# A change to a kernel

A Trainium2 kernel in Tile. Each change is traced through the code before it is run; then its result is given, and at the end why.

## The inputs

From the reference program:

~~~python
D_MODEL = 1024
BATCH = 1
SEQ = 512
DEPTH = 2
GRID_W = 64
CTX_LEN = 256
N_BRANCH = 4
BRANCH_W = D_MODEL // 2
CONV_W = 3
MLSTM_HEADS = 4
MLSTM_HD = BRANCH_W // MLSTM_HEADS
MLSTM_CHUNK = 64
POOL_WINDOWS = (2, 4, 8, 16)
POOL_GW = BRANCH_W // len(POOL_WINDOWS)
ATT_HEAD_DIM = 64
ATT_Q_HEADS = BRANCH_W // ATT_HEAD_DIM
ATT_KV_HEADS = 2
ATT_WINDOW = 128
ATT_BLOCK = 128
ROPE_BASE = 10000.0
SC_W = BRANCH_W
D_FF = 2816
EPS = 1e-6
SPLITS = (BRANCH_W, BRANCH_W, BRANCH_W, BRANCH_W, 4 * MLSTM_HEADS,
          BRANCH_W,
          ATT_Q_HEADS * ATT_HEAD_DIM, ATT_KV_HEADS * ATT_HEAD_DIM, ATT_KV_HEADS * ATT_HEAD_DIM,
          SC_W, SC_W, SC_W,
          N_BRANCH * D_MODEL)
IN_WIDTH = sum(SPLITS)
kernel_name = 'hybrid_mlstm_pool_swa_conv_diffusion_block'
_drawn_inputs = setup_inputs
def setup_inputs(seed: int = 0) -> dict:
    key = jax.random.key(seed)
    ks = jax.random.split(key, 20)
    D = D_MODEL
    nrm = lambda k, shape, s: jax.random.normal(k, shape, jnp.float32) * s
    x = nrm(ks[0], (BATCH, SEQ, D), 1.0)
    c = nrm(ks[1], (BATCH, D), 1.0)
    ctx = nrm(ks[2], (BATCH, CTX_LEN, D), 1.0)
    c_ctx = nrm(ks[3], (D,), 1.0)
    w_mod = nrm(ks[4], (DEPTH, D, 6 * D), 0.5 * D ** -0.5)
    b_mod = nrm(ks[5], (DEPTH, 6 * D), 0.01)
    norm_g = 1.0 + nrm(ks[6], (DEPTH, 4, D), 0.05)
    w_in = nrm(ks[7], (DEPTH, D, IN_WIDTH), D ** -0.5)
    mlstm_qk_conv = nrm(ks[8], (DEPTH, CONV_W, 2 * BRANCH_W), CONV_W ** -0.5)
    in_bias = nrm(ks[9], (DEPTH, 2, MLSTM_HEADS), 0.1)
    f_bias = jnp.linspace(3.0, 6.0, MLSTM_HEADS)[None, None] + nrm(ks[10], (DEPTH, 2, MLSTM_HEADS), 0.1)
    mlstm_gate_bias = jnp.concatenate([in_bias, f_bias], axis=1)
    pool_w = nrm(ks[11], (DEPTH, len(POOL_WINDOWS), POOL_GW, POOL_GW), POOL_GW ** -0.5)
    pool_scale = 1.0 + nrm(ks[12], (DEPTH, BRANCH_W), 0.05)
    attn_sink = nrm(ks[13], (DEPTH, ATT_Q_HEADS), 0.5)
    sconv_w = nrm(ks[14], (DEPTH, CONV_W, SC_W), CONV_W ** -0.5)
    w_branch = nrm(ks[15], (DEPTH, N_BRANCH, BRANCH_W, D), BRANCH_W ** -0.5)
    w_out = nrm(ks[16], (DEPTH, D, D), D ** -0.5)
    ffn_up = nrm(ks[17], (DEPTH, D, 2 * D_FF), D ** -0.5)
    ffn_conv = nrm(ks[18], (DEPTH, CONV_W, 2 * D_FF), CONV_W ** -0.5)
    ffn_down = nrm(ks[19], (DEPTH, D_FF, D), D_FF ** -0.5)
    return {'x': x, 'c': c, 'ctx': ctx, 'c_ctx': c_ctx, 'w_mod': w_mod, 'b_mod': b_mod, 'norm_g': norm_g,
            'w_in': w_in, 'mlstm_qk_conv': mlstm_qk_conv, 'mlstm_gate_bias': mlstm_gate_bias,
            'pool_w': pool_w, 'pool_scale': pool_scale, 'attn_sink': attn_sink, 'sconv_w': sconv_w,
            'w_branch': w_branch, 'w_out': w_out, 'ffn_up': ffn_up, 'ffn_conv': ffn_conv, 'ffn_down': ffn_down}
def setup_inputs(seed=0):
    import zlib
    import numpy as np
    out = dict(_drawn_inputs(seed))
    spreads = {}
    factors = {}
    for name, (base, spread) in spreads.items():
        noise = np.random.default_rng([zlib.crc32(name.encode()), seed]).standard_normal(out[name].shape)
        drawn = base * np.exp(spread * noise) if base else spread * noise
        out[name] = jnp.asarray(drawn.astype(out[name].dtype))
    for name, factor in factors.items():
        out[name] = (out[name] * factor).astype(out[name].dtype)
    return out
~~~

## The kernel

This version passes the check below. Parts that the changes do not touch are left out, as marked.

~~~python
import math
from itertools import cycle
from contextlib import ExitStack
import concourse.bass as bass
import concourse.tile as tile
from concourse import mybir
from concourse.bass import ds, ts
from concourse._compat import with_exitstack
F32 = mybir.dt.float32
F32R = mybir.dt.float32r
AF = mybir.ActivationFunctionType
ALU = mybir.AluOpType
AX = mybir.AxisListType
PSUM = bass.MemoryType.PSUM
P = 128
ARENA = 121 * 256
RATE_GATES = (1, 1.2)
RATE_MOD = 0.25
FIRST_GATES = (9, 18)
GATE_STOPS = (8, 16)
KV_CUT = (512, 256)
EDGES = ((0, 3, 6, 9, 12, 15, 17, 22), (0, 4, 8, 12, 15, 18, 22))
DOWN_ROWS = (5, 4)
DOWN_AHEAD = (2, 1)
D = 1024
KC = 8
TX = 512
TC = 256
T = 768
NT = 6
HM = 4
DFF = 2816
NF = DFF // P
EPS = 1e-6
O_Q, O_K, O_V, O_O, O_G, O_P = 0, 512, 1024, 1536, 2048, 2064
O_AQ, O_AK, O_AV = 2576, 3088, 3216
O_S9, O_S10, O_S11, O_BG = 3344, 3856, 4368, 4880
@with_exitstack
def block_kernel(
    ctx: ExitStack,
    tc: tile.TileContext,
    x,
    c,
    ctx_in,
    c_ctx,
    w_mod,
    b_mod,
    norm_g,
    w_in,
    qk_conv,
    gate_bias,
    pool_w,
    pool_scale,
    attn_sink,
# ... lines 55 to 66 left out
):
    nc = tc.nc
    PE, ACT, DVE, POOL = nc.tensor, nc.scalar, nc.vector, nc.gpsimd
    uid = [0]
    def nm(s):
        uid[0] += 1
        return f"{s}_{uid[0]}"
    def pool(name, side):
        return tc.alloc_tile_pool(name=nm(name), bufs=1, side=side)
    def t(p, shape, tag, dt=F32, bufs=1):
        return p.tile(shape, dt, tag=tag, name=nm(tag), bufs=bufs)
    class Arena:
        def __init__(self, base, words):
            self.base = base
            self.free = [[0, words, 0]]
            self.clock = 0
        def take(self, n, top=False):
            n = (n + 7) // 8 * 8
            if top:
# ... lines 86 to 90 left out
                return off, n
            best = None
            runs, i = [], 0
            while i < len(self.free):
                k = i
                while k + 1 < len(self.free) and self.free[k][0] + self.free[k][1] == self.free[k + 1][0]:
                    k += 1
                runs.append((i, k, sum(f[1] for f in self.free[i : k + 1])))
                i = k + 1
            for i0, k0, run in runs:
                for i in range(i0, k0 + 1):
                    size, age = 0, 0
                    for k in range(i, k0 + 1):
                        size += self.free[k][1]
                        age = max(age, self.free[k][2])
                        if size >= n:
                            inside = self.free[i][0] > self.free[i0][0]
                            key = (inside, run > n, run, age)
                            if best is None or key < best[0]:
                                best = (key, i, k)
                            break
            if best is None:
                raise MemoryError(f"arena: {n} of {sum(f[1] for f in self.free)} words")
            _, i, k = best
            off = self.free[i][0]
            end = off + n
            rest = [[max(f[0], end), f[0] + f[1] - max(f[0], end), f[2]] for f in self.free[i : k + 1]]
            self.free[i : k + 1] = [f for f in rest if f[1] > 0]
            return off, n
        def give(self, off, n):
            self.clock += 1
            self.free.append([off, n, self.clock])
            self.free.sort()
    class Pool:
        def __init__(self, top=False):
            self.tags = {}
            self.top = top
        def tile(self, shape, dt, tag, name=None, bufs=1):
            n = math.prod(shape[1:])
            slots = self.tags.setdefault(tag, [])
            if len(slots) < bufs:
                s = arena.take(n, self.top)
            else:
                s = slots.pop(0)
                assert s[1] >= n, tag
            slots.append(s)
            return at(name, shape, dt, arena.base + 4 * s[0])
        def place(self, tag):
            return arena.base + 4 * self.tags[tag][-1][0]
        def release(self, *tags):
            for tg in tags or list(self.tags):
                for s in self.tags.pop(tg):
                    arena.give(*s)
    RAW, WH = 5, 3
    words = 2 * KC * T + (RAW + WH) * 1024 + ARENA
    nc.alloc_sbuf_tensor("slab", [P, words], F32)
    base = nc.sbuf_base - 4 * words
    perm = pool("perm", "left")
    def at(name, shape, dt, off):
        return nc.alloc_sbuf_tensor_at(nm(name), shape, dt, offset=off).ap()
    UH = at("UH", [P, KC, T], F32R, base)
    UL = at("UL", [P, KC, T], F32R, base + 4 * KC * T)
    ring = base + 8 * KC * T
    arena = Arena(ring + 4096 * (RAW + WH), ARENA)
    slots = {
        "raw": [ring + 4096 * i for i in range(RAW)],
        "wh": [ring + 4096 * (RAW + i) for i in range(WH)],
    }
    def slot(kind):
        s = slots[kind].pop(0)
        slots[kind].append(s)
        return s
    def more_slots(raw):
        for _ in range(raw):
            slots["raw"].append(arena.base + 4 * arena.take(1024)[0])
    ps_ = {"mm": 2, "b2": 1, "b1": 2, "pool": tc.alloc_tile_pool(name="psum", bufs=1, space=PSUM)}
    def pst(tag, w):
        return ps_["pool"].tile([P, w], F32, tag=tag, name=nm(tag), bufs=ps_[tag])
    def mm():
        return pst("mm", 1024)
    def b2():
        return pst("b2", 1024)
    def b1():
        return pst("b1", 512)
    def small(tag, n, bufs):
        return perm.tile([P, n], F32, tag=tag, name=nm(tag), bufs=bufs)
    crow = t(perm, [16, P], "crow")
    nc.sync.dma_start(crow[0:8, :], c.rearrange("o (k q) -> (o k) q", q=P))
    nc.scalar.dma_start(crow[8:16, :], c_ctx.rearrange("(k q) -> k q", q=P))
    ident = t(perm, [P, P], "ident")
    nc.scalar.dma_start(ident, k_ident)
    mhalf = t(perm, [P, 1], "mhalf")
    POOL.memset(mhalf, -0.5)
    sel = t(perm, [P, 2, 2], "sel")
    POOL.memset(sel, 0.0)
    POOL.memset(sel[:, 0, 0:1], 1.0)
    POOL.memset(sel[:, 1, 1:2], 1.0)
    selr = t(perm, [P, 2, 2], "selr", F32R)
    ACT.copy(selr, sel)
    lnc = t(perm, [P, 1], "lnc")
    POOL.memset(lnc, -0.5 * math.log(P) - 2.0 * math.log(2.0))
    one = t(perm, [P, 1], "one")
    POOL.memset(one, 1.0)
    warm = t(perm, [P, 1], "warm")
    ACT.activation(warm, one, AF.Tanh)
# ... lines 196 to 201 left out
    DVE.scalar_tensor_tensor(cth, cth, 1.0, cc, op0=ALU.add, op1=ALU.mult)
    sc = t(perm, [P, KC, 2], "sc")
    DVE.tensor_scalar(sc.rearrange("p k v -> p v k"), cth, 0.5, None, op0=ALU.mult)
    gates_d = [tc.dram_tile([32, P, T if i == 0 else TX], F32, name=f"gates{i}") for i in range(2)]
    gdram = tc.dram_tile([2, 2, 2, D], F32, name="gdram")
    x1d = tc.dram_tile([T, D], F32, name="x1d")
    x2d = tc.dram_tile([T, D], F32, name="x2d")
    rows_d = [tc.dram_tile([8, 1544], F32, name=f"rows{i}") for i in range(2)]
    low = [POOL]
    def split(raw):
        raw, off = raw
        h = at("wh", [P, 1024], F32R, slot("wh"))
        lo = at("wl", [P, 1024], F32R, off)
        ACT.copy(h, raw)
        low[0].tensor_sub(lo, raw, h.bitcast(F32))
        return h, lo
    def load(src, k):
        off = slot("raw")
        raw = at("raw", [P, 1024], F32, off)
        nc.sync.dma_start(raw.rearrange("p (k c) -> p k c", k=k), src)
        return raw, off
    ahead = {}
    def wcols(l, w, col):
        if (l, col) in ahead and w.tensor.name == w_in.tensor.name:
            return ahead.pop((l, col))
        return split(load(w[:, col : col + P].rearrange("(k p) c -> p k c", p=P), KC))
    def umap(part, q):
        a, b = {0: (0, TX), 1: (TX, T), None: (0, T)}[part]
        return [(UL if q else UH)[:, k, a:b] for k in range(KC)]
    def spans(hx, hc, cut=TX):
        return ([(0, c0, c0 + cut) for c0 in range(0, TX, cut)] if hx else []) + ([(1, TX, T)] if hc else [])
    def even(hc):
        return [(None, 0, T // 2), (None, T // 2, T)] if hc else [(0, 0, TX)]
    def wide(ps, hc):
        return ps[:, TX - T // 2 : TX + T // 2] if hc else ps
# ... lines 237 to 250 left out
    def proj(*args):
        for _ in proj_steps(*args):
            pass
    def fm_steps(wts, ps, sps, stops=(), parts=1):
        u = [{sp[0]: umap(sp[0], q) for sp in sps} for q in range(2)]
        return proj_steps(ps, *wts, u[0], u[1], KC, lambda i: i * P, sps, stops, parts)
    def fm(l, w, col, hc, place=mm):
        wts = wcols(l, w, col)
        ps = wide(place(), hc)
        for _ in fm_steps(wts, ps, even(hc)):
            pass
        return ps
    def fms(l, w, cols, cut, on, mid):
# ... lines 264 to 267 left out
        for i, sp in enumerate(sps):
# ... lines 269 to 271 left out
            for wt, ps, (col, hc) in zip(wts, pss, cols):
                if sp[0] == 1 and not hc:
                    continue
                for _ in fm_steps(wt, ps, [sp], range(0, 24, 4), 2 if l == 0 and col < 4880 else 1):
                    if n >= on:
                        next(mid, None)
                n += 1
        return pss
    def params(l, q):
        prow = perm.tile([P, P], F32, tag="prow", name=nm("prow"), bufs=1)
# ... lines 282 to 288 left out
        pc = perm.tile([P, 120], F32, tag="pcol", name=nm("pcol"), bufs=2)
        DVE.tensor_copy(pc, ps[:, 0:120])
        sk = perm.tile([P, 8], F32, tag="sink", name=nm("sink"), bufs=2)
        q.dma_start(sk, attn_sink[l].partition_broadcast(P))
        return pc, sk
    def conv_params(l):
        fc = perm.tile([P, 132], F32, tag="fcol", name=nm("fcol"), bufs=2)
        fr = ffn_conv[l].rearrange("n (k q) -> (n k) q", q=P)
        for i in range(2):
            fro = perm.tile([66, P], F32, tag="prow", name=nm("frow"), bufs=1)
            nc.sync.dma_start(fro, fr[66 * i : 66 * (i + 1), :])
            ps = b1()
            PE.transpose(ps[:, 0:66], fro, ident[0:66, 0:66])
            DVE.tensor_copy(fc[:, 66 * i : 66 * (i + 1)], ps[:, 0:66])
        return fc
    pcs = {}
    halves = (slice(0, D // 2), slice(D // 2, D))
    mods = [perm.tile([P, 6, KC, 2], F32, tag="mod", name=nm("mod"), bufs=2) for _ in range(2)]
    def mod_finish(l, ch, row, md, ks=slice(0, KC)):
        pc = pcs[l][0]
        ps = b1()
        for k in range(KC)[ks]:
# ... lines 311 to 314 left out
            )
        mc = mods[l][:, ch, ks]
        shape = [P, len(range(KC)[ks]), 2]
        DVE.tensor_tensor(
            mc,
            ps[:, 0:16].rearrange("p (k v) -> p k v", v=2)[:, ks],
            pc[:, ch * 8 : ch * 8 + 8][:, ks].unsqueeze(2).to_broadcast(shape),
            op=ALU.add,
        )
        if ch in (1, 4):
            g = pc[:, 48 + (0 if ch == 1 else 16) :][:, 0:8][:, ks]
            DVE.scalar_tensor_tensor(mc, mc, 1.0, g.unsqueeze(2).to_broadcast(shape), op0=ALU.add, op1=ALU.mult)
        elif ch in (2, 5):
            g = pc[:, 48 + (8 if ch == 2 else 24) :][:, 0:8]
            gc = md.tile([P, 2, KC], F32, tag="gc", name=nm("gc"), bufs=1)
            DVE.tensor_tensor(
# ... lines 331 to 334 left out
            gr = md.tile([16, P], F32, tag="gr", name=nm("gr"), bufs=1)
            DVE.tensor_copy(gr, ps2[0:16, 0:P])
            nc.sync.dma_start(gdram[l, ch // 3].rearrange("v (k q) -> (v k) q", q=P), gr)
    def mod_dve(l, ch, md):
        vs = (0, 1) if (l == 0 or ch < 2) else (0,)
        row = []
        for hf in range(2):
            acc = {v: md.tile([P, 512], F32, tag=f"macc{v}", name=nm("macc"), bufs=1) for v in vs}
            for k2 in range(4):
                mr = md.tile([P, 2, 512], F32, tag="mraw", name=nm("mraw"), bufs=2)
                nc.sync.dma_start(
                    mr,
                    w_mod[l, k2 * 256 : (k2 + 1) * 256, ch * D + hf * 512 : ch * D + (hf + 1) * 512].rearrange(
                        "(k p) c -> p k c", p=P
                    ),
                )
                for kk in range(2):
                    k = 2 * k2 + kk
                    for v in vs:
                        if k == 0:
                            DVE.tensor_scalar(acc[v], mr[:, kk], sc[:, k, v : v + 1], None, op0=ALU.mult)
                        else:
                            DVE.scalar_tensor_tensor(
                                acc[v], mr[:, kk], sc[:, k, v : v + 1], acc[v], op0=ALU.mult, op1=ALU.add
                            )
                if k2 == 1:
                    yield
            ps = b1()
            hi = at("mh", [P, 2, 512], F32R, md.place("mraw"))
            for i, v in enumerate(vs):
                lo = at("ml", [P, 512], F32R, md.place(f"macc{v}"))
                ACT.copy(hi[:, v], acc[v])
                low[0].tensor_sub(lo, acc[v], hi[:, v].bitcast(F32))
                for m in (hi[:, v], lo):
                    PE.matmul(
                        ps[0:2, :],
                        lhsT=selr[:, v, :],
                        rhs=m,
                        start=i == 0 and m is not lo,
                        stop=i == len(vs) - 1 and m is lo,
                    )
            r = md.tile([2, 512], F32, tag="mrow", name=nm("mrow"), bufs=2)
            ACT.copy(r, ps[0:2, :])
            row.append(r)
            yield
        mod_finish(l, ch, row, md)
    def mod_load(tag, ch, hf, k2, md):
        mr = md.tile([P, 2, 512], F32, tag=tag, name=nm(tag), bufs=4)
        nc.sync.dma_start(
            mr,
            w_mod[0, k2 * 256 : (k2 + 1) * 256, ch * D + hf * 512 : ch * D + (hf + 1) * 512].rearrange(
                "(k p) c -> p k c", p=P
            ),
        )
        return mr
    def mod_row(ch, hf, ps, md):
        r = md.tile([2, 512], F32, tag=f"row{ch}", name=nm("mrow"), bufs=2)
        ACT.copy(r, ps[0:2, :])
        mod_finish(0, ch, {hf: r}, md, slice(4 * hf, 4 * hf + 4))
    def mod_first(ch, hf, md):
        acc = [md.tile([P, 512], F32, tag=f"macc{v}", name=nm("macc"), bufs=1) for v in range(2)]
        for k2 in range(4):
            mr = mod_load("mraw", ch, hf, k2, md)
            for kk in range(2):
                k = 2 * k2 + kk
                for v in range(2):
                    if k == 0:
                        DVE.tensor_scalar(acc[v], mr[:, kk], sc[:, k, v : v + 1], None, op0=ALU.mult)
                    else:
                        DVE.scalar_tensor_tensor(
# ... lines 405 to 408 left out
        for v in range(2):
            PE.matmul(ps[0:2, :], lhsT=sel[:, v, :], rhs=acc[v], start=v == 0, stop=v == 1)
        mod_row(ch, hf, ps, md)
        yield
    def mod_pe(ch, hf, md):
        ps = b1()
        for k2 in range(4):
            mr = mod_load("praw", ch, hf, k2, md)
            for kk in range(2):
                k = 2 * k2 + kk
                PE.matmul(ps[0:2, :], lhsT=sc[:, k, :], rhs=mr[:, kk], start=k == 0, stop=k == KC - 1)
            yield
        mod_row(ch, hf, ps, md)
    def square(np_, ss, src):
        sq = np_.tile([P, D // 2], F32, tag="sq", name=nm("sq"), bufs=2)
        ACT.activation(sq, src, AF.Square, scale=D**-0.5, accum_out=ss)
    def rstd(s0, s1):
        ms = small("ms", 1, 6)
        POOL.tensor_scalar(ms, s0, s1, EPS, op0=ALU.add, op1=ALU.add)
        r = small("rs", 1, 6)
        POOL.tensor_tensor(r, ms, mhalf, op=ALU.pow)
        return r
    def to_u(np_, l, which, j0, xns, ks=range(KC)):
# ... lines 432 to 435 left out
        for k in ks:
# ... lines 437 to 439 left out
            tt = np_.tile([P, n], F32, tag="tt", name=nm("tt"), bufs=3)
# ... lines 441 to 446 left out
    def gains(np_, l, which, hc):
        gs = []
        for part in range(2 if hc else 1):
            g = np_.tile([P, D], F32, tag=f"gt{part}", name=nm("gt"), bufs=1)
            nc.sync.dma_start(g, gdram[l, which, part].partition_broadcast(P))
            gs.append(g)
        return gs
    def residual(np_, gs, j, y, src, v, dst, last):
        xr = np_.tile([P, D], F32, tag="xr", name=nm("xr"), bufs=2)
# ... lines 456 to 460 left out
        r = rstd(s0[:, 0:1], s0[:, 1:2])
        s1 = None if last else small("ss", 2, 8)
        for i, h in enumerate(halves):
            DVE.scalar_tensor_tensor(xr[:, h], v[:, h], r, xr[:, h], op0=ALU.mult, op1=ALU.add)
            if not last:
                square(np_, s1[:, i : i + 1], xr[:, h])
        nc.sync.dma_start(dst, xr)
        if not last:
            r = rstd(s1[:, 0:1], s1[:, 1:2])
            ACT.activation(v[:, halves[0]], xr[:, halves[0]], AF.Copy, scale=r)
            DVE.tensor_scalar(v[:, halves[1]], xr[:, halves[1]], r, None, op0=ALU.mult)
    def dwconv(dst, src, w, hc):
        n = T if hc else TX
        ACT.activation(dst[:, 0:n], src[:, 0:n], AF.Copy, scale=w[1])
        for a, b in ((0, TX),) + (((TX, T),) if hc else ()):
            DVE.scalar_tensor_tensor(
                dst[:, a + 1 : b], src[:, a : b - 1], w[0], dst[:, a + 1 : b], op0=ALU.mult, op1=ALU.add
            )
            DVE.scalar_tensor_tensor(
                dst[:, a : b - 1], src[:, a + 1 : b], w[2], dst[:, a : b - 1], op0=ALU.mult, op1=ALU.add
            )
    def gate_prep(l, gp, cols):
# ... lines 483 to 485 left out
        gl = t(gp, [P, KC, 100], "gl", F32R)
        POOL.memset(gh.bitcast(F32), 0.0)
        POOL.memset(gl.bitcast(F32), 0.0)
        brow = t(gp, [1, 100], "brow")
        POOL.memset(brow, 0.0)
        ones = t(gp, [1, 256], "ones")
        POOL.memset(ones, 1.0)
        for i, q in enumerate((0, 2, 1, 3)):
            s = graw[:, :, 4 * q : 4 * q + 4]
# ... lines 495 to 509 left out
        R = 36
        def row(tag, n=T):
            return gp.tile([R, n], F32, tag=tag, name=nm(tag), bufs=1)
        ig, lf = row("ig"), row("lf")
        for dst, p0 in ((ig, 0), (lf, 64)):
            POOL.memset(dst, 0.0)
            DVE.tensor_copy(dst[0:4, 0:TC], ps[32 * (p0 > 0) : 32 * (p0 > 0) + 4, TX:T])
            DVE.tensor_copy(dst[0:4, TC:T], ps[32 * (p0 > 0) : 32 * (p0 > 0) + 4, 0:TX])
# ... lines 518 to 522 left out
        DVE.scalar_tensor_tensor(lf, lf, 0.0, t1, op0=ALU.min, op1=ALU.subtract)
        m = row("m")
        DVE.tensor_tensor_scan(m, lf, ig, 0.0, op0=ALU.add, op1=ALU.max)
        keep = row("t1")
        POOL.memset(keep, 1.0)
        POOL.memset(keep[:, 0:T:P], 0.0)
        b = row("b")
        DVE.tensor_tensor_scan(b, keep, lf, 0.0, op0=ALU.mult, op1=ALU.add)
# ... lines 531 to 534 left out
        mp = row("mp", NT)
        POOL.memset(mp[:, 0:1], 0.0)
        DVE.tensor_copy(mp[:, 1:NT], m[:, P - 1 : T - 1 : P])
        stg = row("stg", 1544)
        dcy = row("dcy", 8)
        POOL.memset(dcy, 0.0)
        DVE.tensor_tensor(dcy[:, 0:NT], rr[:, P - 1 : T : P], mp, op=ALU.add)
        ACT.activation(stg[:, 1536:1544], dcy, AF.Exp)
        def natural(dst, src, fn):
            fn(dst[0:4, TX:T], src[0:4, 0:TC], lnc[0:4])
            fn(dst[0:4, 0:TX], src[0:4, TC:T], lnc[0:4])
            fn(dst[32:36, 0:T][:, ::-1], src[32:36, 0:T], lnc[32:36])
        POOL.memset(stg[:, 0:1536], 0.0)
        natural(stg[:, 0:T], rr, lambda o, i, b: DVE.tensor_copy(o, i))
        v3 = lambda a: a.rearrange("p (c t) -> p c t", t=P)
        t2 = row("ig")
        DVE.tensor_tensor(v3(t2), v3(rr), mp.unsqueeze(2).to_broadcast([R, NT, P]), op=ALU.add)
# ... lines 552 to 555 left out
        for i in range(3):
            n_ = row(f"nat{i}")
            POOL.memset(n_, 0.0)
            nat.append(n_)
        natural(nat[0], cs, lambda o, i, b: DVE.tensor_scalar(o, i, b, None, op0=ALU.add))
        t3 = row("lf")
        DVE.tensor_tensor(
# ... lines 563 to 575 left out
    def att_prep(l, ap):
        rope = t(ap, [P, 2, TX], "rope")
        mask = t(ap, [P, 768], "mask")
        nc.scalar.dma_start(rope, k_rope)
        (nc.sync if l == 0 else nc.scalar).dma_start(mask, k_mask)
        kh = [t(ap, [P, T], f"kh{g}", F32R) for g in range(2)]
        kl = [t(ap, [P, T], f"kl{g}", F32R) for g in range(2)]
        vv = t(ap, [P, NT, 2, P], "vv", F32R)
        return rope, mask, kh, kl, vv
    def attention(l, ap, pools, kept, ys, pc, sk, mid):
        hc = l == 0
        rope, mask, kh, kl, vv = kept
        def roped(ps, hcx):
            n = T if hcx else TX
            q = ap.tile([P, T], F32, tag="qraw", name=nm("qraw"), bufs=2)
            ACT.copy(q[:, 0:n], ps[:, 0:n])
            pr = b1()
            PE.matmul(pr, lhsT=rotm, rhs=q[:, 0:TX], start=True, stop=True)
            tmp = ap.tile([P, TX], F32, tag="rtmp", name=nm("rtmp"), bufs=1)
            DVE.tensor_mul(tmp, pr, rope[:, 1])
            DVE.tensor_mul(q[:, 0:TX], q[:, 0:TX], rope[:, 0])
            DVE.tensor_add(q[:, 0:TX], q[:, 0:TX], tmp)
            return q
        psk, psv, *psq = fms(l, w_in[l], ((O_AK, True), (O_AV, True), (O_AQ, hc)), KV_CUT[l], 0, mid)
# ... lines 600 to 607 left out
        v = ap.tile([P, T], F32, tag="qraw", name=nm("qraw"), bufs=2)
# ... lines 609 to 616 left out
        yield
        bp = pools[0]
        av_part = iter(())
        for jq in range(4):
            q = roped(psq.pop() if psq else fm(l, w_in[l], O_AQ + jq * P, hc), hc)
            n = T if hc else TX
            X = bp.tile([P, 2, T], F32R, tag="X", name=nm("X"), bufs=2)
# ... lines 624 to 630 left out
            for i in range(6 if hc else 4):
                pt = bp.tile([P, 2, 648], F32, tag="pt", name=nm("pt"), bufs=2)
# ... lines 633 to 643 left out
                for hd in range(2):
# ... lines 645 to 669 left out
                    if hd:
                        DVE.reciprocal(den, den)
                        for q in range(2):
                            DVE.tensor_scalar(pt[:, q, 0:w], pt[:, q, 0:w], den[:, q : q + 1], None, op0=ALU.mult)
                    if next(av_part, 0) is None:
                        yield
                def finish(i=i, jq=jq, g=g, kts=kts, pt=pt):
                    av = b1()
                    last = None
                    def times(k0, kk, ph, pl):
                        for r in (ph, pl):
                            for a, kt in enumerate(kk):
                                PE.matmul(
                                    av[:, 0:256],
                                    lhsT=vv[:, kt, g, :],
                                    rhs=r[:, a * 256 : a * 256 + 256],
                                    start=k0 + a == 0 and r is ph,
                                    stop=k0 + a == len(kts) - 1 and r is pl,
                                )
                    for k0 in range(0, len(kts), 2):
# ... lines 690 to 699 left out
                        ph = bp.tile([P, 512], F32R, tag="ph", name=nm("ph"), bufs=2)
                        pl = bp.tile([P, 512], F32R, tag="pl", name=nm("pl"), bufs=2)
                        ACT.copy(ph[:, 0:nn], tp[:, 0:nn])
                        DVE.tensor_sub(pl[:, 0:nn], tp[:, 0:nn], ph[:, 0:nn].bitcast(F32))
                        if last:
                            times(*last)
                        last = (k0, kk, ph, pl)
                        yield
                    times(*last)
                    lo = bp.tile([64, 256], F32, tag="avl", name=nm("avl"), bufs=1)
                    ACT.copy(lo, av[64:128, 0:256])
                    yr = bp.tile([P, P], F32, tag="yr", name=nm("yr"), bufs=2)
# ... lines 712 to 722 left out
    def mlstm_head(l, h, cols, pc, ml, ct, hml):
# ... lines 724 to 726 left out
        def conv_silu(col, f, tag, c):
            w = T if c else TX
            ps = fm(l, w_in[l], col, c)
            cv = ct.tile([P, T], F32, tag="ct", name=nm("cv"), bufs=2)
            dwconv(cv, ps, [pc[:, 80 + 8 * i + f :][:, 0:1] for i in range(3)], c)
            th = ct.tile([P, T], F32, tag="ct", name=nm("th"), bufs=2)
            ACT.activation(th[:, 0:w], cv[:, 0:w], AF.Tanh, scale=0.5)
            o = ml.tile([P, T], F32, tag=tag, name=nm(tag), bufs=1)
            DVE.scalar_tensor_tensor(o[:, 0:w], th[:, 0:w], 1.0, cv[:, 0:w], op0=ALU.add, op1=ALU.mult)
            return o
        def colap(q, j, d):
            return cols[:, j // 3, (j % 3) * 108 + q * 36 + 32 * d + h :][:, 0:1]
        k2 = conv_silu(O_K + h * P, 4 + h, "k2", True)
        ps = fm(l, w_in[l], O_V + h * P, True)
        vs = ct.tile([P, T], F32, tag="ct", name=nm("vs"), bufs=2)
        ACT.copy(vs, ps[:, 0:T])
        v1 = ml.tile([P, NT, 130], F32, tag="v1", name=nm("v1"), bufs=1)
        POOL.memset(v1[:, :, 128:129], 1.0)
        for a in range(2):
            pv = b1()
# ... lines 747 to 749 left out
        kw = [ml.tile([P, NT, P], F32, tag=f"kw{d}", name=nm("kw"), bufs=1) for d in range(2)]
        for a in range(2):
# ... lines 752 to 754 left out
            for j in range(3):
                jj = 3 * a + j
                ACT.activation(kw[0][:, jj], pk[:, j * P : (j + 1) * P], AF.Copy, scale=colap(1, jj, 0))
                DVE.tensor_scalar(kw[1][:, jj], pk[:, j * P : (j + 1) * P], colap(1, jj, 1), None, op0=ALU.mult)
        yield
        q2 = conv_silu(O_Q + h * P, h, "q2", hc)
        E = []
        ibs = []
        for d in range(2):
            rb = ml.tile([P, T], F32, tag="rb", name=nm("rb"), bufs=1)
            nc.sync.dma_start(rb, rows_d[l][4 * d + h, 0:T].partition_broadcast(P))
            e = ml.tile([P, NT, P], F32, tag=f"E{d}", name=nm("E"), bufs=1)
            for j in range(njs):
                ACT.activation(e[:, j], rb[:, j * P : (j + 1) * P], AF.Exp, bias=colap(0, j, d))
            sg = 1 if d == 0 else -1
            POOL.affine_select(
                e[:, 0:njs],
                e[:, 0:njs],
# ... lines 773 to 777 left out
            )
            E.append(e)
        yield
        for a in range(2):
# ... lines 782 to 796 left out
        hs = ml.tile([P, NT, P], F32, tag="hs", name=nm("hs"), bufs=1)
        for d in range(2):
            order = [4, 5, 0, 1, 2, 3] if d == 0 else [5, 4, 3, 2, 1, 0]
            ib = ml.tile([P, 776], F32, tag="ib", name=nm("ib"), bufs=1)
            nc.sync.dma_start(ib, rows_d[l][4 * d + h, T : T + 776].partition_broadcast(P))
            C = [None]
            for a in range(2):
# ... lines 804 to 807 left out
                for i, j in enumerate(js):
                    ci = 3 * a + i
                    cn = ml.tile([P, 129], F32, tag="C", name=nm("C"), bufs=6)
                    if ci == 0:
                        DVE.tensor_copy(cn, pu[:, 0:129])
                    else:
# ... lines 814 to 820 left out
                        )
                    C.append(cn)
            qs = ml.tile([P, T], F32, tag="qs", name=nm("qs"), bufs=1)
            POOL.tensor_mul(qs[:, 0:n], q2[:, 0:n], ib[:, 0:n])
            yield
            A = b2()
# ... lines 827 to 833 left out
            for a in range(2):
# ... lines 835 to 849 left out
                else:
                    hb = ml.tile([P, 3, P], F32, tag="rb", name=nm("hb"), bufs=1)
# ... lines 852 to 855 left out
        th = ct.tile([P, T], F32, tag="ct", name=nm("th3"), bufs=2)
# ... lines 857 to 862 left out
    def new_ys(yp, hc):
        w = T if hc else TX
        both = [[yp.tile([P, w], F32R, tag=f"y{q}", name=nm("ys"), bufs=4) for _ in range(4)] for q in range(2)]
        views = lambda a, b: [[y[:, a:b] for y in ys] for ys in both]
        return {0: views(0, TX), 1: views(TX, T) if hc else None, None: both}
    def put_ys(ys, f, src, hc):
        for part, (a, b) in enumerate(((0, TX), (TX, T))):
            if part == 1 and not hc:
                continue
            h, lo = ys[part][0][f], ys[part][1][f]
            ACT.copy(h, src[:, a:b])
            DVE.tensor_sub(lo, src[:, a:b], h.bitcast(F32))
    def gate_tile(l, nb, f, p, stops=()):
        n = T if l == 0 else TX
        wts = wcols(l, w_in[l], O_BG + nb * D + f * P)
        pg = wide(mm(), l == 0)
        yield from fm_steps(wts, pg, even(l == 0), stops)
        th = p.tile([P, T], F32, tag="th", name=nm("bth"), bufs=2 if l == 0 else 4)
        ACT.activation(th[:, 0:n], pg[:, 0:n], AF.Tanh, scale=0.5)
        yield th
    def early_gates(l, nbs, p):
        n = T if l == 0 else TX
        for nb in nbs:
            for f in range(8):
                for th in gate_tile(l, nb, f, p, GATE_STOPS):
                    if th is None:
                        yield
                nc.sync.dma_start(gates_d[l][nb * 8 + f, :, 0:n], th[:, 0:n])
                yield
    def merge(l, nb, ys, acc, ct, first, kept, last=False):
        hc = l == 0
        places = cycle((mm, mm, b2) if last else (mm,))
        n = T if hc else TX
        yh, yl = ({p: y and y[q] for p, y in ys.items()} for q in range(2))
        for f in range(8):
            if kept:
                th = ct.tile([P, T], F32, tag="th", name=nm("bth"), bufs=2 if hc else 4)
# ... lines 900 to 903 left out
            if ff == 0:
                bw = split(
                    load(w_branch[l, nb, :, f * P : (f + 2) * P].rearrange("(k p) c -> p k c", p=P), 4)
                )
            pb = wide(next(places)(), hc)
            proj(pb, bw[0], bw[1], yh, yl, 4, lambda i: i * 256 + ff * P, even(hc))
            pb = pb[:, 0:n]
            if first:
                DVE.scalar_tensor_tensor(acc[f][:, 0:n], th[:, 0:n], 1.0, pb, op0=ALU.add, op1=ALU.mult)
            else:
                DVE.scalar_tensor_tensor(pb, th[:, 0:n], 1.0, pb, op0=ALU.add, op1=ALU.mult)
                DVE.tensor_add(pb if last else acc[f][:, 0:n], acc[f][:, 0:n], pb)
            if last:
                ACT.activation(UH[:, f, 0:n], pb, AF.Copy, scale=0.5)
                DVE.scalar_tensor_tensor(
# ... lines 919 to 921 left out
    def sconv_branch(l, ys, pc, ct):
        hc = l == 0
        n = T if hc else TX
        for f in range(4):
            pss = []
            for o in (O_S10, O_S11, O_S9):
                ps = fm(l, w_in[l], o + f * P, hc)
                if o == O_S10:
                    z = ct.tile([P, T], F32, tag="pd", name=nm("z"))
                    ACT.copy(z[:, 0:n], ps[:, 0:n])
                elif o == O_S11:
                    DVE.tensor_mul(z[:, 0:n], ps[:, 0:n], z[:, 0:n])
                    cv = ct.tile([P, T], F32, tag="sa", name=nm("zc"))
# ... lines 935 to 939 left out
    def pool_branch(l, ys, pc, ct):
        hc = l == 0
        n = T if hc else TX
        WD = 816
        for g in range(4):
            ps = fm(l, w_in[l], O_P + g * P, hc)
            pd = ct.tile([P, WD], F32, tag="pd", name=nm("pd"))
            POOL.memset(pd[:, 0:16], 0.0)
            POOL.memset(pd[:, 528:544], 0.0)
            ACT.copy(pd[:, 16:528], ps[:, 0:TX])
            if hc:
                POOL.memset(pd[:, 800:816], 0.0)
                ACT.copy(pd[:, 544:800], ps[:, TX:T])
            wd = WD if hc else 544
            s = ct.tile([P, WD], F32, tag="sa", name=nm("s"))
            DVE.tensor_add(s[:, 1:wd], pd[:, 0 : wd - 1], pd[:, 1:wd])
            a, b = 1, wd
            for q in range(g):
                d = 1 << q
                s2 = ct.tile([P, WD], F32, tag=("sb", "sa")[q % 2], name=nm("s"))
                DVE.tensor_add(s2[:, a + d : b - d], s[:, a : b - 2 * d], s[:, a + 2 * d : b])
                s, a, b = s2, a + d, b - d
            iv = ct.tile([P, T], F32, tag="th", name=nm("iv"), bufs=2 if hc else 4)
# ... lines 963 to 966 left out
            def ending(g=g, iv=iv):
                pw = ct.tile([P, P], F32, tag="pw", name=nm("pw"), bufs=1)
                nc.sync.dma_start(pw, pool_w[l, g])
                yb = ct.tile([P, T], F32, tag=("sb", "sa")[g % 2], name=nm("yb"))
                for i, w in ((0, TX), (TX, TC)) if hc else ((0, TX),):
                    py = b1()
                    PE.matmul(py[:, 0:w], lhsT=pw, rhs=iv[:, i : i + w], start=True, stop=True)
                    ACT.activation(yb[:, i : i + w], py[:, 0:w], AF.Copy, scale=pc[:, 116 + g : 117 + g])
                put_ys(ys, g, yb, hc)
            if g:
                last()
            last = ending
            yield
        last()
        yield
    def run(*gens):
        live = [[g, r, 0.0] for g, r in gens]
        while live:
            for g in list(live):
                g[2] += g[1]
                while g[2] >= 1:
                    g[2] -= 1
                    try:
                        next(g[0])
                    except StopIteration:
                        live.remove(g)
                        break
    def seq(*gens):
        for g in gens:
            yield from g
    def xsrc(l, j):
        if l == 0:
            return x[0, j * P : (j + 1) * P, :] if j < 4 else ctx_in[0, (j - 4) * P : (j - 3) * P, :]
        return x2d[j * P : (j + 1) * P, :]
    n0 = Pool()
    xts = []
    def load_x(j):
        xt = n0.tile([P, D], F32, tag="x0" if j < 4 else "x1", name=nm("x0"), bufs=4)
        xts.append(xt)
        if j < 4:
            nc.sync.dma_start(xt, xsrc(0, j))
    def first(j):
        xt = xts[j]
        sq = n0.tile([P, D], F32, tag="sq", name=nm("sq"), bufs=1)
        ss = small("ss", 2, 8)
        ACT.activation(sq, xt, AF.Square, scale=D**-0.5, accum_out=ss[:, 0:1])
        r = rstd(ss[:, 0:1], 0.0)
        if j < 2:
            ACT.activation(xt, xt, AF.Copy, scale=r)
        else:
            DVE.tensor_scalar(xt, xt, r, None, op0=ALU.mult)
    def firsts():
        for j in range(4):
            yield
            load_x(j)
            first(j)
        for col in (O_AK, O_AV, O_AQ):
            ahead[0, col] = wcols(0, w_in[0], col)
        for j in (4, 5):
            load_x(j)
    pcs[0] = params(0, nc.scalar)
    for hf in range(2):
        run((mod_first(1, hf, n0), 1), (mod_pe(0, hf, n0), 1), (firsts() if hf == 0 else iter(()), 1))
        list(to_u(n0, 0, 0, 0, xts[0:4], range(4 * hf, 4 * hf + 4)))
    n0.release(*[tg for tg in n0.tags if tg not in ("x1", "sq", "tt")])
    def late():
        for j in (4, 5):
            nc.sync.dma_start(xts[j], xsrc(0, j))
            yield
        for j in (4, 5):
            first(j)
            yield
        yield from to_u(n0, 0, 0, 4, xts[4:6])
        n0.release()
    late = late()
    rotm = t(perm, [P, P], "rotm")
    nc.sync.dma_start(rotm, k_rot)
    for l in range(2):
        low[0] = POOL
        if l == 1:
            more_slots(raw=2)
        hc = l == 0
        njs = NT if hc else 4
        n = T if hc else TX
        pc, sk = pcs[l]
        yp = Pool(l == 0)
        cols = t(yp, [P, 2, 324], "cols")
        ys = new_ys(yp, hc)
        ap = Pool()
        kept = att_prep(l, ap)
        gp = Pool()
        prep = gate_prep(l, gp, cols)
        pools = []
        att = attention(l, ap, pools, kept, ys, pc, sk, late)
        gates = early_gates(l, (2, 0, 3), ap)
        for g in (att, prep) + (gates,) * FIRST_GATES[l]:
            next(g)
        list(prep)
        gp.release()
        bp = Pool()
        pools.append(bp)
        side = [(gates, RATE_GATES[l])]
        if l == 0:
            side.append((seq(*[mod_dve(0, ch, bp) for ch in (2, 4, 3, 5)]), RATE_MOD))
        run((att, 1), *side)
        bp.release()
        ap.release()
        low[0] = DVE
        mg = Pool()
        acc = [t(mg, [P, n], f"acc{f}") for f in range(8)]
        for tg in ("pd", "sa", "sb"):
            t(mg, [P, 816], tg)
        hml = [t(mg, [P, n], f"hml{f}") for f in range(4)]
        ml = Pool()
        def fills():
            yield from merge(l, 2, ys, acc, mg, True, True)
            y2 = new_ys(yp, hc)
            yield from sconv_branch(l, y2, pc, mg)
            yield from merge(l, 3, y2, acc, mg, False, True)
            y3 = new_ys(yp, hc)
            yield from pool_branch(l, y3, pc, mg)
            yield from merge(l, 1, y3, acc, mg, False, False)
        mp = Pool()
        y4 = {}
        def heads():
            for h in range(4):
                yield from mlstm_head(l, h, cols, pc, ml, mg, hml)
            ml.release()
            y4.update(new_ys(mp, hc))
            for f in range(4):
                put_ys(y4, f, hml[f], hc)
                yield
        run((heads(), 1), (fills(), 1))
        yp.release()
        mg.release("ct", "pd", "sa", "sb", "pw", *[f"hml{f}" for f in range(4)])
        wr = Pool()
        def rows(wr, w, k, bufs):
            raw, _ = load(w[k * P : (k + 1) * P, :].unsqueeze(1), 1)
            h = wr.tile([P, 1024], F32R, tag="wrh", name=nm("wrh"), bufs=bufs)
            lo = wr.tile([P, 1024], F32R, tag="wrl", name=nm("wrl"), bufs=bufs)
            ACT.copy(h, raw)
            low[0].tensor_sub(lo, raw, h.bitcast(F32))
            return h, lo
        fc = conv_params(l)
        ws = []
        if not hc:
            UH, UL = (at("U1", [P, KC, TX], F32R, base + 4 * KC * TX * i) for i in range(2))
            arena.give(-(RAW + WH) * 1024 - 2 * KC * TC, 2 * KC * TC)
        for k, _ in enumerate(merge(l, 0, y4, acc, mg, False, True, True)):
            if k < 6:
                ws.append(rows(wr, w_out[l], k, KC))
        mg.release("th")
        mp.release()
        ws += [rows(wr, w_out[l], k, KC) for k in range(len(ws), KC)]
        mg.release()
        yb = Pool()
        y = [t(yb, [P, D], f"y{j}") for j in range(njs)]
        np_ = Pool()
        gs = gains(np_, l, 0, hc)
        late = iter(())
        for j in range(njs):
            ps = mm() if j % 3 < 2 else b2()
            for k in range(KC):
                for pi, (m_, q) in enumerate(((UH, 0), (UH, 1), (UL, 0))):
                    for h in halves:
                        PE.matmul(
                            ps[:, h],
                            lhsT=m_[:, k, j * P : (j + 1) * P],
                            rhs=ws[k][q][:, h],
# ... lines 1136 to 1138 left out
            if j % 2 == 0:
                list(late)
            residual(np_, gs, j, ps, xsrc(l, j), y[j], x1d[j * P : (j + 1) * P, :], False)
            if j % 2:
                late = to_u(np_, l, 1, j - 1, y[j - 1 : j + 1])
        wr.release()
        wr = Pool()
        fp = Pool()
        if l == 1:
            more_slots(raw=4)
        ring = cycle((mm, mm, b2))
        pss = []
        def up_pair(f):
# ... lines 1152 to 1157 left out
            for q in range(2):
                ps = pss.pop(0) if pss else fm(l, ffn_up[l], cols[q], hc, lambda: next(ring)())
                cvt = fp.tile([P, T], F32, tag="cv", name=nm("fcv"), bufs=3)
                dwconv(cvt, ps, [fc[:, 44 * i + 22 * q + f :][:, 0:1] for i in range(3)], hc)
                cv.append(cvt)
            ACT.activation(cv[0][:, 0:n], cv[0][:, 0:n], AF.Silu)
            DVE.tensor_mul(cv[1][:, 0:n], cv[0][:, 0:n], cv[1][:, 0:n])
            ah = wr.tile([P, n], F32R, tag="ah", name=nm("ah"), bufs=5)
            al = wr.tile([P, n], F32R, tag="al", name=nm("al"), bufs=5)
# ... lines 1167 to 1169 left out
        def down(av, ws, j, ps, i0, i1, hs=(halves,)):
            for hh in hs:
                for i in range(i0, i1):
                    for pi, (q, r) in enumerate(((0, 0), (0, 1), (1, 0))):
                        for h in hh:
                            PE.matmul(
                                ps[:, h],
                                lhsT=av[i][q][:, j * P : (j + 1) * P],
                                rhs=ws[i][r][:, h],
                                start=pi == 0 and i == 0,
                                stop=pi == 2 and i == len(av) - 1,
                            )
        def ffn():
            edges = EDGES[l]
            pairs = [up_pair(0)]
            for g in range(len(edges) - 1):
                lo, hi = edges[g], edges[g + 1]
                while len(pairs) < hi:
                    pairs.append(up_pair(len(pairs)))
                    yield
                ws = [rows(wr, ffn_down[l], f, DOWN_ROWS[l]) for f in range(lo, hi)]
                if hi < NF:
                    pairs.append(up_pair(hi))
                    yield
                if hi == NF:
                    break
                for j in range(njs):
                    ps = next(ring)()
                    down(pairs[lo:hi], ws, j, ps, 0, hi - lo)
                    if g == 0:
                        ACT.copy(y[j], ps)
                    else:
                        DVE.tensor_add(y[j], ps, y[j])
                yield
            ffn.last = (pairs[lo:hi], ws)
        if l == 0:
            pcs[1] = params(1, nc.sync)
            up = ffn()
            for _ in range(2):
                next(up)
            run((up, 1), (seq(*[mod_dve(1, ch, fp) for ch in (1, 0, 2, 4, 3, 5)]), 1))
        else:
            run((ffn(), 1))
        fp.release()
        np_ = Pool()
        av, ws = ffn.last
        gs = gains(np_, l, 1, hc)
        late = iter(())
        pss = []
        for j in range(DOWN_AHEAD[l]):
            pss.append(next(ring)())
            down(av, ws, j, pss[j], 0, len(av) - 1)
        for j in range(njs):
            end = j == njs - 1
            if j < DOWN_AHEAD[l]:
                down(av, ws, j, pss[j], len(av) - 1, len(av))
            else:
                pss.append(next(ring)())
                down(av, ws, j, pss[j], 0, len(av), [halves[0:1], halves[1:2]] if end else [halves])
            if j % 2 == 0:
                list(late)
            for h in halves if end else [slice(0, D)]:
                DVE.tensor_add(y[j][:, h], pss[j][:, h], y[j][:, h])
            dst = x2d[j * P : (j + 1) * P, :] if l == 0 else out[0, j * P : (j + 1) * P, :]
            residual(np_, gs, j, y[j], x1d[j * P : (j + 1) * P, :], y[j], dst, l == 1)
            if l == 0 and j % 2:
                late = to_u(np_, 1, 0, j - 1, y[j - 1 : j + 1])
        if l == 0:
            def ending(np_, yb, late):
                yield from late
                np_.release()
                yb.release()
            late = ending(np_, yb, late)
            wr.release()
            np_.release("gt0", "gt1", "xr", "sq")
            yb.release(*[f"y{j}" for j in range(4)])
            continue
# ... lines 1247 to 1251 left out
_INS = [
# ... lines 1253 to 1272 left out
_OUTS = [((1, 512, 1024), "float32")]
def _constants():
# ... lines 1275 to 1289 left out
    mask = np.zeros((P, 768), f)
    i, j = np.arange(P)[:, None], np.arange(P)[None, :]
    mask[:, 256:384] = np.where(j >= i, 0.0, -1e30)
    mask[:, 512:640] = np.where(j <= i, 0.0, -1e30)
# ... lines 1294 to 1300 left out
def kernel(**inputs):
# ... lines 1302 to 1307 left out
    arrays, args = {}, []
    src = [(f"in_{n}_dram", inputs[n]) for n in _INS] + list(_constants().items())
    for name, a in src:
        a = _np.ascontiguousarray(a)
        arrays[name] = a
        args.append(nc.dram_tensor(name, a.shape, _mybir.dt.from_np(a.dtype), kind="ExternalInput").ap())
    for i, (shape, dtype) in enumerate(_OUTS):
        dt = _mybir.dt.from_np(_np.dtype(dtype))
        args.append(nc.dram_tensor(f"out_{i}_dram", shape, dt, kind="ExternalOutput").ap())
    with _tile.TileContext(nc) as tc:
# ... lines 1318 to 1322 left out
~~~

## The check

Each version is built for the chip and then run in the instruction-level simulator with its race detector on. The run must end, and the outputs must be finite and agree with the reference within bounds. A version can fail by a data race, a semaphore race, a deadlock, NaN or inf, wrong values, a read of memory that it has not written, or a refusal by the build. The simulator fills memory that was never written with NaN and refuses most reads of bytes that still belong to an earlier tile. Tile gives a tile its slot at its first write; tiles of one tag take their slots in the order in which the code first writes them, while other ready work may be reordered; a deadlock over slots is found when the kernel is built.

## Change 1, to the kernel above

~~~diff
--- before.py
+++ after.py
@@ -15,7 +15,8 @@
 P = 128
 ARENA = 121 * 256
 RATE_GATES = (1, 1.2)
-RATE_MOD = 0.25
+RATE_MOD = 0.1
+RATE_MID = 0.55
 FIRST_GATES = (9, 18)
 GATE_STOPS = (8, 16)
 KV_CUT = (512, 256)
@@ -141,6 +142,19 @@
             for tg in tags or list(self.tags):
                 for s in self.tags.pop(tg):
                     arena.give(*s)
+    class Scratch:
+        def __init__(self, **places):
+            self.places = places
+            self.last = {}
+        def tile(self, shape, dt, tag, name=None, bufs=1):
+            if tag in self.places:
+                self.last[tag] = self.places[tag].pop(0)
+                self.places[tag].append(self.last[tag])
+            else:
+                self.last[tag] = slot("raw")
+            return at(name, shape, dt, self.last[tag])
+        def place(self, tag):
+            return self.last[tag]
     RAW, WH = 5, 3
     words = 2 * KC * T + (RAW + WH) * 1024 + ARENA
     nc.alloc_sbuf_tensor("slab", [P, words], F32)
@@ -1042,7 +1056,7 @@
     rotm = t(perm, [P, P], "rotm")
     nc.sync.dma_start(rotm, k_rot)
     for l in range(2):
-        low[0] = POOL
+        low[0] = DVE
         if l == 1:
             more_slots(raw=2)
         hc = l == 0
@@ -1067,11 +1081,10 @@
         pools.append(bp)
         side = [(gates, RATE_GATES[l])]
         if l == 0:
-            side.append((seq(*[mod_dve(0, ch, bp) for ch in (2, 4, 3, 5)]), RATE_MOD))
+            side.append((mod_dve(0, 2, bp), RATE_MOD))
         run((att, 1), *side)
         bp.release()
         ap.release()
-        low[0] = DVE
         mg = Pool()
         acc = [t(mg, [P, n], f"acc{f}") for f in range(8)]
         for tg in ("pd", "sa", "sb"):
@@ -1090,13 +1103,21 @@
         y4 = {}
         def heads():
             for h in range(4):
+                if h == 2:
+                    list(mids)
                 yield from mlstm_head(l, h, cols, pc, ml, mg, hml)
             ml.release()
             y4.update(new_ys(mp, hc))
             for f in range(4):
                 put_ys(y4, f, hml[f], hc)
                 yield
-        run((heads(), 1), (fills(), 1))
+        mids = iter(())
+        if l == 0:
+            tmp = Scratch(
+                macc0=[mg.place("hml2")], macc1=[mg.place("hml3")], mrow=[mg.place("sb"), mg.place("hml2")]
+            )
+            mids = seq(*[mod_dve(0, ch, tmp) for ch in (4, 3)])
+        run((heads(), 1), (fills(), 1), (mids, RATE_MID))
         yp.release()
         mg.release("ct", "pd", "sa", "sb", "pw", *[f"hml{f}" for f in range(4)])
         wr = Pool()
@@ -1207,7 +1228,7 @@
             up = ffn()
             for _ in range(2):
                 next(up)
-            run((up, 1), (seq(*[mod_dve(1, ch, fp) for ch in (1, 0, 2, 4, 3, 5)]), 1))
+            run((up, 1), (seq(mod_dve(0, 5, fp), *[mod_dve(1, ch, fp) for ch in (1, 0, 2, 4, 3, 5)]), 1.3))
         else:
             run((ffn(), 1))
         fp.release()
~~~

### Trace

**Step 1. Hunks in order.**
- Constants: `RATE_MOD` 0.25 → 0.1, and a new `RATE_MID = 0.55`.
- New class `Scratch`: `tile` rotates through given addresses, or takes `slot("raw")`. `place` returns the last address.
- `low[0] = DVE` at the top of each layer. The later `low[0] = DVE` is removed.
- The attention side job shrinks to `mod_dve(0, 2, bp)`.
- `heads()` drains `mids` at `h == 2`. `mids` runs channels 4 and 3 with scratch over `hml2`, `hml3`, `sb` and the raw ring.
- The layer 0 FFN side job gains `mod_dve(0, 5, fp)` first, and its rate becomes 1.3.

**Step 2. Does `Scratch` give `mod_dve` every tag it asks for?** `mod_dve` asks for `macc0`, `macc1`, `mraw` and `mrow`. The first, second and fourth are in `places`; `mraw` falls to the ring. `mod_finish` asks for `gc` and `gr` only under `elif ch in (2, 5)`, and channels 4 and 3 avoid that arm. Lines 311 to 314 are left out. Sizes: `mr` is [P, 2, 512], 4096 bytes, exactly one raw slot. The accumulators are 2048 bytes in a 3072-byte `hml` tile, and `mrow` spans 2048 bytes of the 3264-byte `sb`. `mg.place("sb")` and the `hml` places run after those tags are created. All fit.

**Step 3. `macc0` and the second `mrow` share `hml2`. Is a live value lost?**
- Channel 4, half 0: acc0 is in hml2, acc1 in hml3, and `r` in sb.
- Half 1: acc0 is in hml2 again. `ACT.copy(hi...)`, the subtraction into `lo` at the same address and the matmuls are all written before `ACT.copy(r, ps[0:2, :])`, which goes to hml2. That copy also consumes the result of those matmuls.
- Next resume: `mod_finish` reads sb and hml2. Only then does channel 3 write acc0 to hml2. Its two rows take sb, then hml2.

The rotation has period two with two rows per channel, so it stays in phase.

**Step 4. `hi = at("mh", ..., md.place("mraw"))`: can another generator have taken that slot?** The only yield inside the k2 loop is at `k2 == 1`. From the k2 = 3 load through the matmuls there is none, so `last["mraw"]` is still this job's slot. The accumulators have consumed its data.

**Step 5. The reverse question: do the new ring loads overwrite a `wl` that others still need?** `fm` consumes its weights before any yield. `merge` keeps `bw` from `ff == 0` to the next f. If `bw` is in raw slot s, the `mids` resume takes two slots (k2 0, 1 or k2 2, 3). A head's first segment takes two, for O_K and O_V. That uses s+1 to s+4 of five, and the second half of `bw` is then read with no new load where `kept` is true. Slot s is just reached, not taken. At rate 0.55, `mids` never gets two resumes in one round. No loss on ordinary rounds.

**Step 6. The drain at `h == 2` may take more slots at once. Is `bw` pending then?** `mids` needs nine resumes: four segments per channel, plus the last finish. By itself that takes 17 rounds. If each head has N yields, the drain comes after 2N rounds, and `fills` has also taken 2N steps. Some yields in `mlstm_head`, `merge` and `sconv_branch` lie in omitted lines. With one yield per f in `merge`, as the `k < 6` consumer with its eight rows suggests, an even count ends on an odd f, where `bw` is used up. The sconv loop has four trips, so its own count is even for a fixed number of yields per trip. The drain then meets no half-used `bw`. For N = 7 only one loading segment remains; for N = 8, none.

**Step 7. `hml2`, `hml3` and `sb` owners.** Heads 0 and 1 have their own `hml`. `list(mids)` precedes `mlstm_head` for h = 2, so `mod_finish` has read row 1 in program order before head 2 writes. `sb` is named by `pool_branch` only in printed code. It follows two merges of eight steps and sconv, about step 21 even with four sconv yields, while `mids` ends by round 17. The merge with `kept` false, which adds a gate load, comes later still.

**Step 8. Generator control.** `mids` is bound before `run`. After the drain, `next` raises `StopIteration` and `run` removes the entry. For layer 1, `iter(())` does the same. `heads` and `mids` are separate generators, so there is no re-entry.

**Step 9. PSUM `b1`, two buffers.** Each `mod_dve` use of `b1` begins and ends in one segment. It could starve only if the heads held both across a yield. The printed lines show no `b1` tile held across a yield; other lines of `mlstm_head` are left out. `mod_dve` beside `finish`, which holds one `av`, had the same need. No blocking cycle is visible.

**Step 10. `low[0] = DVE`.** `tensor_sub` takes raw and h from SBUF, all 128 partitions starting at 0, so the quadrant clause for two SBUF inputs (the Trainium skill, VectorE: DVE Perf Modes) is not met. The first `wcols` calls before the loop still use POOL. Legal.

**Step 11. Are the modulation results ready for their readers?** Channel 2 finishes in the attention `run`, before `gains(np_, l, 0, hc)`. Channels 3 and 4 finish before the post-mixer `to_u`. Channel 5 writes `gdram[0, 1]` in the FFN `run`, before `gains(np_, l, 1, hc)`. `pcs[0]` survives, since `pcol` has two buffers and only `params(1)` follows. `mods[0]` is persistent.

**Step 12. FFN arena, layer 0, in words.** y 6144, wrh and wrl 10240, ah and al 7680, cv 2304, macc 1024, mraw 2048, mrow 1024, gc 16, gr 128: 30608 of 30976, so 1472 bytes spare. The tag set is unchanged, but `gc` and `gr` now come in round 4, before the last four 1024-word row tiles in round 5. Free then: 4608 words, 4464 after the two small ones, with 4096 needed. `take` prefers the smallest run, so one long run or a 512-word remainder works. An exact 1024-word run beside a larger one would be spoilt. The layout depends on omitted lines (`up_pair`, where `np_` must be released), so this remains a possible build refusal, not a shown one.

**Step 13. Weighing.** No certain fault appears. The riskiest new access is the scratch in `hml2`, closed by `list(mids)` before head 2. The remaining doubts are arena fragmentation in the FFN and the hidden yields. The forecast is that the version will pass.

Verdict before the run: it passes the check (chance of passing: 80 in 100).

### Result

The version passed the check. It also gave the right result on a Trainium2 chip.

## Why change 1 passed

A near version read memory that it had not written, or went out of bounds:

~~~text
RuntimeError: Attempt to read data for sbuf tensor hml2_1092_1093_3917 (id: 584) accessed memory that's potentially conflicting with
  - ml_1731_7000 (line 164, id: 926)
~~~

From that version to this one:

~~~diff
--- before.py
+++ after.py
@@ -17,5 +17,5 @@
 RATE_GATES = (1, 1.2)
 RATE_MOD = 0.1
-RATE_MID = 0.2
+RATE_MID = 0.55
 FIRST_GATES = (9, 18)
 GATE_STOPS = (8, 16)
@@ -1104,4 +1104,6 @@
         def heads():
             for h in range(4):
+                if h == 2:
+                    list(mids)
                 yield from mlstm_head(l, h, cols, pc, ml, mg, hml)
             ml.release()
@@ -1110,11 +1112,11 @@
                 put_ys(y4, f, hml[f], hc)
                 yield
-        side = []
+        mids = iter(())
         if l == 0:
             tmp = Scratch(
-                macc0=[mg.place("hml2")], macc1=[mg.place("hml3")], mrow=[mg.place("hml1"), mg.place("sb")]
+                macc0=[mg.place("hml2")], macc1=[mg.place("hml3")], mrow=[mg.place("sb"), mg.place("hml2")]
             )
-            side.append((seq(*[mod_dve(0, ch, tmp) for ch in (4, 3)]), RATE_MID))
-        run((heads(), 1), (fills(), 1), *side)
+            mids = seq(*[mod_dve(0, ch, tmp) for ch in (4, 3)])
+        run((heads(), 1), (fills(), 1), (mids, RATE_MID))
         yp.release()
         mg.release("ct", "pd", "sa", "sb", "pw", *[f"hml{f}" for f in range(4)])
~~~

The easiest place to break is the borrowed storage. `macc0` and one `mrow` live in `hml2`, and `macc1` in `hml3`, while `heads()`, which writes those tiles later, runs beside `mids`. `mids` needs nine resumes, so 17 rounds at 0.55 and 45 at 0.2. Head 2 starts after 2N rounds, N being the yields of one head. The printed lines give four, the one in the loop over `d` counted twice, and more may be left out. The rate alone is therefore not shown to keep `mids` ahead of head 2: at N = 4 it would not. `list(mids)` at `h == 2` does: every scratch write and the last `mod_finish` read come earlier in program order than head 2's own writes.

The near version has 0.2 and no drain. Its message shows it: a read of `hml2` met bytes taken over by `ml`, the low half that `mod_dve` places on `macc0`. Likely head 2 had written its result, and a late `mids` segment then overlaid it.

The new second `mrow` place is safe as well. `ACT.copy(r, ps[0:2, :])` needs the matmuls that read `lo` in `hml2`, and two rows per channel keep the rotation in phase. In the printed code `sb` is first used by `pool_branch` in its second step. With one yield per f in `merge` that is after at least 16 merge steps, when `mids` has ended; lines of `sconv_branch` are left out. The deciding rule, that the simulator refuses most reads, as the earlier tensor, of bytes taken by a later one, comes from the message and the check.

The trace in hindsight. The forecast was right. Step 7 decided it, with step 3 for the shared row place. Recounted: nine resumes, 17 rounds, 30608 of 30976 words, 1472 bytes spare, 4608 then 4464 words free.

Step 5 counts the ring slots from printed loads; a load by O_O would sit in left-out lines of `mlstm_head`. Step 6 guesses one yield per f in `merge` and an even sconv count. Steps 7 (for `sb`), 9 and 12 rest on unseen lines too. The pass settles them for this build: no weight slot was lost, `b1` did not block, and the FFN arena found its runs. The near message confirms the hazard that step 7 closed. Step 7 names the drain but does not say that, for small N, the rate would not suffice alone.

To carry over. When a paced side job borrows tiles that another generator will write later, compare its resumes divided by its rate with the owner's start, and look for a forced drain before the owner's first write.
